# A change to a kernel

A Trainium2 kernel in raw Bass. Each change is traced through the code before it is run; then its result is given, and at the end why.

## The inputs

From the reference program:

~~~python
D_MODEL = 1024
BATCH = 1
SEQ = 256
DEPTH = 1
CHUNK = 64
PLE_DIM = 256
RMS_EPS = 1e-6
LN_EPS = 1e-5
SGU_HEADS = 8
SGU_HEAD_DIM = 128
SGU_WIDTH = SGU_HEADS * SGU_HEAD_DIM
SGU_LEN = 128
SSM_HEADS = 16
SSM_HEAD_DIM = 64
SSM_INNER = SSM_HEADS * SSM_HEAD_DIM
SSM_GROUPS = 4
SSM_STATE = 128
SSM_CONV = 4
SSD_CHUNK = 128
SSM_CONV_DIM = SSM_INNER + 2 * SSM_GROUPS * SSM_STATE
N_EXPERTS = 32
TOP_K = 4
D_FF_EXPERT = 1024
SWIGLU_LIMIT = 7.0
SWIGLU_ALPHA = 1.702
MOE_BLOCK = 256
OFF_U = 0
OFF_V = OFF_U + SGU_WIDTH
OFF_Z = OFF_V + SGU_WIDTH
OFF_XBC = OFF_Z + SSM_INNER
OFF_DT = OFF_XBC + SSM_CONV_DIM
OFF_GA = OFF_DT + SSM_HEADS
OFF_GB = OFF_GA + D_MODEL
IN_PROJ_DIM = OFF_GB + D_MODEL
kernel_name = "hybrid_sgu_ssd_moe_streaming_block"
_drawn_inputs = setup_inputs
def setup_inputs(seed: int = 0) -> dict:
    key = jax.random.key(seed)
    ks = iter(jax.random.split(key, 40))
    def nrm(shape, scale):
        return jax.random.normal(next(ks), shape, jnp.float32) * scale
    def gain(shape):
        return 1.0 + nrm(shape, 0.05)
    L = DEPTH
    dt0 = jnp.exp(jax.random.uniform(next(ks), (L, SSM_HEADS), jnp.float32)
                  * (math.log(0.1) - math.log(0.001)) + math.log(0.001))
    dt_bias = dt0 + jnp.log(-jnp.expm1(-dt0))
    a_log = jnp.log(jax.random.uniform(next(ks), (L, SSM_HEADS), jnp.float32, 1.0, 16.0))
    return {
        "x": nrm((BATCH, SEQ, D_MODEL), 1.0),
        "p": nrm((L, BATCH, SEQ, PLE_DIM), 1.0),
        "mix_norm": gain((L, D_MODEL)),
        "w_in": nrm((L, D_MODEL, IN_PROJ_DIM), D_MODEL ** -0.5),
        "sgu_ln_g": gain((L, SGU_WIDTH)),
        "sgu_ln_b": nrm((L, SGU_WIDTH), 0.02),
        "sgu_w": nrm((L, SGU_HEADS, SGU_LEN, SGU_LEN), SGU_LEN ** -0.5),
        "sgu_b": 1.0 + nrm((L, SGU_HEADS, SGU_LEN), 0.1),
        "conv_w": nrm((L, SSM_CONV, SSM_CONV_DIM), SSM_CONV ** -0.5),
        "conv_b": nrm((L, SSM_CONV_DIM), 0.02),
        "dt_bias": dt_bias,
        "a_log": a_log,
        "d_skip": 1.0 + nrm((L, SSM_HEADS), 0.1),
        "ssm_norm": gain((L, SSM_INNER)),
        "w_branch_a": nrm((L, SGU_WIDTH, D_MODEL), SGU_WIDTH ** -0.5),
        "w_branch_b": nrm((L, SSM_INNER, D_MODEL), SSM_INNER ** -0.5),
        "w_out": nrm((L, D_MODEL, D_MODEL), D_MODEL ** -0.5),
        "ffn_norm": gain((L, D_MODEL)),
        "w_router": nrm((L, D_MODEL, N_EXPERTS), D_MODEL ** -0.5),
        "b_router": nrm((L, N_EXPERTS), 0.01),
        "w1": nrm((L, N_EXPERTS, D_MODEL, 2 * D_FF_EXPERT), D_MODEL ** -0.5),
        "b1": nrm((L, N_EXPERTS, 2 * D_FF_EXPERT), 0.01),
        "w2": nrm((L, N_EXPERTS, D_FF_EXPERT, D_MODEL), D_FF_EXPERT ** -0.5),
        "b2": nrm((L, N_EXPERTS, D_MODEL), 0.01),
        "ple_norm": gain((L, D_MODEL)),
        "w_ple_gate": nrm((L, D_MODEL, D_MODEL), D_MODEL ** -0.5),
        "w_ple_proj": nrm((L, PLE_DIM, D_MODEL), PLE_DIM ** -0.5),
        "final_norm": gain((D_MODEL,)),
    }
def setup_inputs(seed=0):
    import zlib
    import numpy as np
    out = dict(_drawn_inputs(seed))
    spreads = {}
    factors = {'sgu_ln_b': 3.396, 'b1': 8.0, 'b2': 8.0, 'ple_norm': 7.762}
    for name, (base, spread) in spreads.items():
        noise = np.random.default_rng([zlib.crc32(name.encode()), seed]).standard_normal(out[name].shape)
        drawn = base * np.exp(spread * noise) if base else spread * noise
        out[name] = __import__('jax').numpy.asarray(drawn.astype(out[name].dtype))
    for name, factor in factors.items():
        out[name] = (out[name] * factor).astype(out[name].dtype)
    return out
~~~

## The kernel

This version passes the check below. Parts that the changes do not touch are left out, as marked.

~~~python
from contextlib import ExitStack
import concourse.bass as bass
from concourse import mybir
FP32 = mybir.dt.float32
FP32R = mybir.dt.float32r
I32 = mybir.dt.int32
ALU = mybir.AluOpType
ACT = mybir.ActivationFunctionType
AX = mybir.AxisListType
P = 128
D = 1024
TOKENS = 256
TT = TOKENS // P
KT = D // P
W = 512
HALVES = D // W
CHUNK = 64
SGU_HEADS = 8
HEADS = 16
# ... lines 20 to 26 left out
PLE = 256
E = 32
TOPK = 4
F = 1024
# ... lines 31 to 35 left out
OFF_U, OFF_V, OFF_Z, OFF_XBC = 0, D, 2 * D, 3 * D
OFF_DT = OFF_XBC + CONV_TILES * P
OFF_GA = OFF_DT + HEADS
OFF_GB = OFF_GA + D
SLOTS = 64
OVF = TOKENS * TOPK // SLOTS
RW1, RW2 = 2, 4
W1C, W2C = KT // RW1, KT // RW2
NCH = W1C + W2C
# ... lines 45 to 50 stand in the diff
WEIGHTS = [("xbc", b, j) for b in range(4) for j in range(2)]
WEIGHTS += [(n, b, kh) for n in NATURAL for b in range(2) for kh in range(2)]
HALF_OF = {name: i for i, name in enumerate(WEIGHTS)}
NB = 4
FIRST_WA = HALF_OF["wa", 0, 0]
SPLIT = HALF_OF["pg", 0, 0]
def unit_order():
    two = [(a, b) for a in range(TT) for b in range(2)]
    nat = lambda n: [(n, b, t) for b in range(HALVES) for t in range(TT)]
# ... lines 60 to 70 left out
    u += nat("z")
    u += [("state", h) for h in range(2)]
    u += [("yd", 0, 0), ("yd", 0, 1), ("yd", 1, 0), ("yo", 0), ("yd", 1, 1), ("yo", 1)]
# ... lines 74 to 83 stand in the diff
BANKS = 8
# ... lines 85 to 87 left out
def build(nc, x_in, p_in, mix_norm, w_in, sgu_ln_g, sgu_ln_b, sgu_w, sgu_b, conv_w, conv_b, dt_bias,
# ... lines 89 to 91 left out
    with ctx:
        def sb(name, shape, dt=FP32):
            return ctx.enter_context(nc.sbuf_tensor(name, shape, dt))
        def sem(name):
            return ctx.enter_context(nc.semaphore(name))
        def alias(name, at, shape, dt=FP32R):
# ... lines 98 to 101 left out
        X_AT, HT_AT = 0, TT * D * 4
        BLK_AT = HT_AT + KT * TOKENS * 4
        RING_AT = BLK_AT + NB * HALF * 4
        CHUNK_BYTES = 2 * F * 4
# ... lines 106 to 109 left out
        a_hi = alias("a_hi", X_AT, [P, KT, TOKENS])
        a_lo = alias("a_lo", HT_AT, [P, KT, TOKENS])
        b_hi = alias("b_hi", RING_AT + 6 * CHUNK_BYTES, [P, KT, TOKENS])
        b_lo = alias("b_lo", RING_AT + 7 * CHUNK_BYTES, [P, KT, TOKENS])
# ... lines 114 to 124 left out
        wring = sb("wring", [P, RING, 2 * F])
        xbcT = sb("xbcT", [P, CONV_TILES, TOKENS])
        vz = sb("vz", [P, 2, TT * D])
        u = sb("u", [P, TT, D])
        ga = sb("ga", [P, TT, D])
        gb = sb("gb", [P, TT, D])
# ... lines 131 to 139 left out
        wr = sb("wr", [P, KT, E])
# ... lines 141 to 166 left out
        def chunk(i, a=0, n=2 * F):
            return wring[:, i, a:a + n]
# ... lines 169 to 175 stand in the diff
        cbm = chunk(4, 512, 1024).rearrange("p (c g q) -> p c g q", c=TT, g=GROUPS)
# ... lines 177 to 183 left out
        ln_g, ln_b = chunk(10, 0, D), chunk(10, D, D)
        sgu_nat = chunk(11, 0, D).rearrange("p (g s) -> p g s", g=SGU_HEADS)
# ... lines 186 to 205 stand in the diff
        act_p = g_sb
        actT = xc[:, 2048:2560]
        y_sb = xc[:, 2560:3072]
        sel = xc[:, 3072:3200].rearrange("p (t s) -> p t s", t=TT)
        selg = xc[:, 3200:3456].rearrange("p (t s) -> p t s", t=TT)
        selgT = xc[:, 3456:3712].rearrange("p (t s) -> p t s", t=TT)
# ... lines 212 to 214 left out
        def table(at, n, rows=P):
# ... lines 216 to 219 left out
        gateT = table(832, TOKENS, E)
# ... lines 221 to 231 left out
        ecnt = table(1736, 4, E)
# ... lines 233 to 235 left out
        banks = [ctx.enter_context(nc.psum_tensor(f"bank{i}", [P, W], FP32)) for i in range(BANKS)]
        ACC = [[banks[t * 2 + dh] for dh in range(2)] for t in range(TT)]
        GLU, LIN, YB, TB = banks[4:8]
# ... lines 239 to 247 left out
        row_half_used = sem("row_half_used")
        wdt_high = sem("wdt_high")
        wdt_low = sem("wdt_low")
        act_high = sem("act_high")
# ... lines 252 to 258 left out
        b2_loaded = sem("b2_loaded")
        fnorm_loaded = sem("fnorm_loaded")
        pg_loaded = [sem(f"pg_loaded{i}") for i in range(4)]
        ovf_loaded = [sem(f"ovf_loaded{i}") for i in range(NCH)]
        b1_high = sem("b1_high")
        b1_low = sem("b1_low")
        wpp_loaded = sem("wpp_loaded")
        p_loaded = sem("p_loaded")
# ... lines 267 to 270 left out
        xn_done = sem("xn_done")
# ... lines 272 to 277 stand in the diff
        conv_done = sem("conv_done")
# ... lines 279 to 293 left out
        y_done = sem("y_done")
        yssq_done = sem("yssq_done")
# ... lines 296 to 298 left out
        merged = sem("merged")
# ... lines 300 to 309 left out
        chunk_used = sem("chunk_used")
# ... lines 311 to 320 left out
        y_copied = sem("y_copied")
        selT_filled = sem("selT_filled")
        selT_done = sem("selT_done")
# ... lines 324 to 327 left out
        acc_done = sem("acc_done")
# ... lines 329 to 349 left out
        def bank_of(name):
            return banks[UNIT[name] % BANKS]
        def wait_filled(eng, name):
            i = UNIT[name]
            eng.wait_ge(filled[i % BANKS], i // BANKS + 1)
        def wait_empty(eng, name):
            i = UNIT[name]
            if i >= BANKS:
                eng.wait_ge(drained[i % BANKS], i // BANKS)
        def wait_taken(eng, *names):
            for name in names:
                i = UNIT[name]
                eng.wait_ge(drained[i % BANKS], i // BANKS + 1)
        def all_of(kind):
            return [n for n in UNITS if n[0] == kind]
        def full(name):
            return filled[UNIT[name] % BANKS]
        def empty(name):
            return drained[UNIT[name] % BANKS]
# ... lines 369 to 384 left out
        def seg4(ap):
            return ap.rearrange("p (a b) -> p a b", b=P)
# ... lines 387 to 390 left out
        def _(sp):
# ... lines 392 to 404 left out
            def load(dst, src, done):
                sp.dma_start(dst, src).then_inc(done, 16)
# ... lines 407 to 436 left out
            def load_chunk(g):
                sp.dma_start(slots[g % NSLOT], chunk_src(g // NCH, g % NCH)).then_inc(loaded[g % NSLOT], 16)
            for i in range(NB, SPLIT):
                weights_used(sp, i - NB)
                load_half(i)
                if i == HALF_OF["gb", 0, 0]:
# ... lines 443 to 455 stand in the diff
                    load_chunk(3)
            for t in range(TT):
                load(x[:, t, :], x_in[0, t * P:(t + 1) * P, :], x_reloaded)
            sp.wait_ge(merged, 4)
# ... lines 460 to 462 left out
            wait_filled(sp, ("wo", 0, 1))
            load_chunk(4)
            load_chunk(5)
            sp.wait_ge(b1_low, 2)
            load(b2_all, b2[0], b2_loaded)
            wait_filled(sp, ("wo", 1, 1))
            for g in range(6, NSLOT):
                load_chunk(g)
# ... lines 471 to 488 stand in the diff
            n = sp.value_load(n_extra[0:1, 0:1], min_val=0, max_val=OVF - 1)
            with sp.If(n > 0):
                sp.wait_ge(ovf_dve, 5)
                with sp.Fori(0, n) as q:
                    e = sp.value_load(ids[0:1, bass.ds(q, 1)], min_val=0, max_val=E - 1)
                    for c in range(NCH):
                        sp.wait_ge(chunk_used, NCH * q + (NCH * E + max(0, c - 3)))
                        sp.dma_start(slots[OVF_SLOTS[c]], chunk_src(e, c)).then_inc(ovf_loaded[c], 16)
# ... lines 497 to 503 left out
        def _(pool):
# ... lines 505 to 519 left out
            def subtract(dst, raw, hi, done):
# ... lines 521 to 537 left out
        def _(pe):
            mm = nc.tensor.matmul
            def transposes(name, parts):
                wait_empty(pe, name)
                bank = bank_of(name)
                for i, part in enumerate(parts):
                    k, m = part.shape
                    last = nc.tensor.transpose(bank[0:m, i * P:i * P + k], part, ident[0:k, 0:k])
                last.then_inc(full(name), 1)
            def dense(name, lhsT, rhs):
                wait_empty(pe, name)
                n = len(lhsT)
                for k in range(n):
                    last = mm(bank_of(name)[:, :], lhsT[k], rhs[k], start=(k == 0), stop=(k == n - 1))
                last.then_inc(full(name), 1)
            def three(out, lhs, rhs, start, stop):
# ... lines 554 to 560 stand in the diff
                    for kh in range(2):
# ... lines 562 to 567 stand in the diff
                                last = three(bank_of((kind, b, t))[:, :], (hi[:, k, cols], lo[:, k, cols]),
                                             (high(i)[:, kk * W:(kk + 1) * W], blk_lo[:, i % NB, kk * W:(kk + 1) * W]),
# ... lines 570 to 577 stand in the diff
            pe.wait_ge(mix_loaded, 16)
            for h in range(HALVES):
# ... lines 580 to 611 left out
            for t in range(TT):
                for k in range(KT):
                    cols, heads = slice(t * P, (t + 1) * P), slice(k * HEADS, (k + 1) * HEADS)
# ... lines 615 to 702 left out
            wait_taken(pe, *all_of("yaT"))
            natural("wa", b_hi, b_lo, [0])
            pe.wait_ge(yb_done, 2)
            for t in range(TT):
# ... lines 707 to 728 stand in the diff
            def logits(t, h):
                wait_taken(pe, ("fT", t, h))
                for k in range(4 * h, 4 * h + 4):
# ... lines 732 to 752 stand in the diff
            rank = bank_of(name)
            mm(rank[:, 0:2 * E], strict[:], mask.rearrange("p t e -> p (t e)"), start=True, stop=False, skip_group_check=True)
            mm(rank[:, E:2 * E], ones[:], mask[:, 0, :], start=False, stop=True, skip_group_check=True)
            mm(rank[:, 2 * E:3 * E], ones[:], mask[:, 0, :], start=False, stop=False, skip_group_check=True)
            mm(rank[:, 2 * E:3 * E], ones[:], mask[:, 1, :], start=False, stop=True,
               skip_group_check=True).then_inc(full(name), 1)
# ... lines 759 to 765 left out
            def scatter(wait):
                wait()
                for t in range(TT):
                    for dh in range(2):
                        last = mm(ACC[t][dh][:, :], selgT[dh * SLOTS:(dh + 1) * SLOTS, t, :],
                                  y_sb[dh * SLOTS:(dh + 1) * SLOTS, :], start=False, stop=True, skip_group_check=True)
                return last
# ... lines 773 to 776 left out
            def streamed(j, r, i=0, **kind):
                def arrived(c):
# ... lines 779 to 785 stand in the diff
                    for kk in range(RW1):
# ... lines 787 to 792 left out
                    last.then_inc(chunk_used, 1)
# ... lines 794 to 796 left out
                for g, bank in enumerate((GLU, LIN)):
                    last = mm(bank[:, :], esel[:, :], b1_pair[:, g * W:(g + 1) * W], start=False, stop=True,
                              skip_group_check=True)
                last.then_inc(hid_filled, 1)
                def ready():
                    pe.wait_ge(sel_done, j + 2)
                    if not first:
                        pe.wait_ge(y_copied, j)
# ... lines 805 to 810 left out
                else:
                    pe.wait_ge(selT_done, j)
                if last_one:
                    scatter(lambda: None)
                pe.wait_ge(actv_done, j + 1)
# ... lines 816 to 832 stand in the diff
                for c in range(W2C):
                    arrived(W1C + c)
                    for kk in range(RW2):
                        for dh in range(2):
                            last = mm(YB[dh * SLOTS:(dh + 1) * SLOTS, :], actT[:, kk * P + c * SLOTS:kk * P + (c + 1) * SLOTS],
                                      at(W1C + c)[:, kk * D + dh * W:kk * D + (dh + 1) * W],
                                      start=(c == 0 and kk == 0), stop=(c == W2C - 1 and kk == RW2 - 1))
# ... lines 840 to 845 stand in the diff
                last = nc.tensor.transpose(TB[0:E, t * P:(t + 1) * P], gj[:, t, 0:E], ident[:])
            last.then_inc(gateT_filled, 1)
            def first_ready():
                pe.wait_ge(sel_done, 1)
# ... lines 850 to 862 stand in the diff
                    last = mm(TB[0:E, 0:1], mask[:, t, :], ones[:, 0:1], start=(t == 0), stop=(t == TT - 1))
                last.then_inc(ovf_mm, 1)
                pe.wait_ge(ovf_dve, 1)
                mm(TB[0:E, 1:2], upper[0:E, 0:E], ecnt[:, 1:2], start=True, stop=True).then_inc(ovf_mm, 1)
# ... lines 867 to 877 left out
                mm(TB[0:1, 448:448 + OVF], row_id[:], onehot[0:E, E:E + OVF], start=True, stop=True).then_inc(ovf_mm, 1)
                pe.wait_ge(ovf_dve, 5)
# ... lines 880 to 893 stand in the diff
                    for i in range(4):
# ... lines 895 to 897 left out
            def gate(b, t, kh, to, at=0, n=W):
                pe.wait_ge(pg_low, 2 * b + kh + 1)
                pe.wait_ge(tail_low, TT * kh + t + 1)
                for k in range(4 * kh, 4 * kh + 4):
                    cols, tokens = slice(k * W + at, k * W + at + n), slice(t * P, (t + 1) * P)
# ... lines 903 to 918 left out
        def _(act):
            fn = nc.scalar.activation
            def split(i, parts=range(2)):
                act.wait_ge(blk_loaded[i % NB], 16 * (i // NB + 1))
                if i < XBC_HALVES:
                    for c in parts:
                        fn(column_half(high(i), c), column_half(blk[:, i % NB, :], c), ACT.Copy).then_inc(blk_high, 1)
                else:
                    fn(high(i), blk[:, i % NB, :], ACT.Copy).then_inc(blk_high, 1)
# ... lines 928 to 949 left out
            def high_parts(kind, dst):
                for t in range(TT):
                    for h in range(2):
                        name = (kind, t, h)
                        wait_filled(act, name)
                        fn(dst[:, 4 * h:4 * h + 4, t * P:(t + 1) * P], seg4(bank_of(name)[:, :]),
                           ACT.Copy).then_inc(act_high, 1)
# ... lines 957 to 979 left out
            def split_ahead(kind, b):
                for kh in range(2):
                    i = HALF_OF[kind, b, kh] + NB - 1
                    if i < SPLIT:
                        split(i)
            def natural(kind, func, dst):
                for b in range(HALVES):
                    if kind in NATURAL:
                        split_ahead(kind, b)
                    for t in range(TT):
                        wait_filled(act, (kind, b, t))
                        fn(dst[:, t, b * W:(b + 1) * W], bank_of((kind, b, t))[:, :], func).then_inc(empty((kind, b, t)), 1)
            def copy(name, dst, src=None):
                wait_filled(act, name)
                fn(dst, bank_of(name)[:, :] if src is None else src, ACT.Copy).then_inc(empty(name), 1)
# ... lines 995 to 1029 left out
            for b in range(HALVES):
                if b:
                    split_ahead("ga", b)
                for t in range(TT):
                    name = ("ga", b, t)
                    wait_filled(act, name)
                    fn(ga[:, t, b * W:(b + 1) * W], bank_of(name)[:, :], ACT.Sigmoid).then_inc(empty(name), 1)
            high_parts("yaT", b_hi)
            natural("gb", ACT.Sigmoid, gb)
            split_ahead("wa", 0)
# ... lines 1040 to 1058 stand in the diff
                    half = x[:, t, b * W:(b + 1) * W]
                    if b + t:
                        act.wait_ge(x1_sq, TT * b + t)
                    fn(x1_junk, half, ACT.Square, accum_out=ssq1[:, t, b:b + 1]).then_inc(x1_sq, 1)
                    if b + t == HALVES:
                        act.wait_ge(x1_sq, TT * HALVES)
# ... lines 1065 to 1068 left out
                    fn(xp[:, t, b * W:(b + 1) * W].rearrange("p (c k q) -> p c q k", k=RW1, q=P),
                       half.rearrange("p (c q k) -> p c q k", k=RW1, q=P), ACT.Copy).then_inc(xp_done, 1)
            fn(table_out[:, 1:2], ones[:, 0:1], ACT.Exp)
            act.wait_ge(neg_max, 1)
# ... lines 1073 to 1079 stand in the diff
                fn(sig_sb, g_sb, ACT.Sigmoid, scale=ALPHA).then_inc(msig_done, 1)
            def take_y(j):
                act.wait_ge(chunk_used, NCH * j + NCH)
                fn(y_sb, YB[:, :], ACT.Copy).then_inc(y_copied, 1)
            def gate_high(b, kh):
                act.wait_ge(pg_loaded[2 * b + kh], 16)
                act.wait_ge(chunk_used, NCH * E - NSLOT + 3 + b)
# ... lines 1087 to 1094 stand in the diff
            take_y(E - 1)
            act.wait_ge(extra_done, 1)
            n = act.value_load(n_extra[0:1, 0:1], min_val=0, max_val=OVF - 1)
            with act.If(n > 0):
# ... lines 1099 to 1110 stand in the diff
                for t in range(TT):
# ... lines 1112 to 1117 left out
            fn(rstd2[:], ssq[:], ACT.Sqrt, bias=eps[:], scale=1.0 / D).then_inc(x2_root, 1)
# ... lines 1119 to 1152 left out
        def _(dve):
# ... lines 1154 to 1156 left out
            def link(ins):
                steps[0] += 1
                ins.then_inc(dve_step, 1)
                dve.wait_ge(dve_step, steps[0])
            osteps = [0]
            def olink(ins):
                osteps[0] += 1
                ins.then_inc(ovf_step, 1)
                dve.wait_ge(ovf_step, osteps[0])
# ... lines 1166 to 1169 left out
            def low_parts(kind, hi, lo, n):
                for t in range(TT):
                    for h in range(2):
                        n += 1
                        dve.wait_ge(act_high, n)
                        cols = (slice(None), slice(4 * h, 4 * h + 4), slice(t * P, (t + 1) * P))
                        name = (kind, t, h)
                        tt(lo[cols], seg4(bank_of(name)[:, :]), hi[cols].bitcast(FP32),
                           ALU.subtract).then_inc(empty(name), 1)
            def weight_low(*halves):
                for i in halves:
                    dve.wait_ge(blk_high, rounded(i))
                    tt(blk_lo[:, i % NB, :], blk[:, i % NB, :], high(i).bitcast(FP32), ALU.subtract).then_inc(nat_low, 1)
# ... lines 1183 to 1339 left out
            def y_take(c, hf):
                name = ("yd", c, hf)
                cols = xs[:, c, hf * W:(hf + 1) * W]
# ... lines 1343 to 1371 left out
            def gate_a(b):
                for t in range(TT):
                    name = ("wa", b, t)
                    cols = ga[:, t, b * W:(b + 1) * W]
                    wait_filled(dve, name)
                    tt(cols, cols, bank_of(name)[:, :], ALU.mult).then_inc(empty(name), 1)
            weight_low(31, 32)
            gate_a(0)
            low_parts("ybT", a_hi, a_lo, 8)
# ... lines 1381 to 1397 stand in the diff
                cols = x[:, t, b * W:(b + 1) * W]
                wait_filled(dve, name)
                tt(cols, cols, bank_of(name)[:, :], ALU.add).then_inc(empty(name), 1)
            def residual_T(t, h):
                name = ("fT", t, h)
                wait_filled(dve, name)
                cp(hT[:, 4 * h:4 * h + 4, t * P:(t + 1) * P], seg4(bank_of(name)[:, :])).then_inc(empty(name), 1)
# ... lines 1405 to 1440 left out
            rank = bank_of(name)
# ... lines 1442 to 1448 left out
            def take_gathered():
                tt(xgT, YB[:, :].rearrange("p (k s) -> p k s", k=KT),
                   fgain[:, :].unsqueeze(2).to_broadcast([P, KT, SLOTS]), ALU.mult).then_inc(xg_done, 1)
            select(0)
            dve.wait_ge(gateT_filled, 1)
            cp(gateT, TB[0:E, 0:TOKENS]).then_inc(gateT_done, 1)
            cp(cnt, rank[0:1, 2 * E:3 * E]).then_inc(empty(("rank",)), 1)
            for r in range(4):
                rows = slice(r * E, (r + 1) * E)
# ... lines 1458 to 1463 stand in the diff
                link(stt(cov, cnt, float(m * SLOTS), cov, ALU.is_gt, ALU.add))
            link(nc.vector.reduce_sum(cnt[:, 0:1], cov, AX.X))
            cp(n_extra[:], cnt[:, 0:1]).then_inc(extra_done, 1)
            def expert(j, last_one=False):
                if not last_one:
                    select(j + 1)
                ts(esel[:, :], halves[:], onehot[:, bass.ds(j, 1)], None, ALU.mult)
                for t in range(TT):
                    last = ts(selg[:, t, :], slot_id[:], rj[:, t, bass.ds(j, 1)], gj[:, t, bass.ds(j, 1)],
                              ALU.is_equal, ALU.mult)
                last.then_inc(aux_done, 1)
                dve.wait_ge(hid_filled, j + 1)
                ts(g_sb, GLU[:, :], LIMIT, None, ALU.min).then_inc(g_done, 1)
                ts(lin_sb, LIN[:, :], LIMIT, -LIMIT, ALU.min, ALU.max).then_inc(loop_step, 1)
                dve.wait_ge(loop_step, 2 * j + 1)
                stt(act_sb, lin_sb, 1.0, g_sb, ALU.add, ALU.mult).then_inc(loop_step, 1)
                dve.wait_ge(loop_step, 2 * j + 2)
                dve.wait_ge(msig_done, j + 1)
                tt(act_p.rearrange("s (k p) -> s p k", k=RW2), act_sb.rearrange("s (p k) -> s p k", k=RW2),
                   sig_sb.rearrange("s (p k) -> s p k", k=RW2), ALU.mult).then_inc(actv_done, 1)
                if not last_one:
                    dve.wait_ge(gathered, j + 2)
                    take_gathered()
                dve.wait_ge(actT_filled, j + 1)
                cp(actT, TB[:, :]).then_inc(actT_done, 1)
                dve.wait_ge(selT_filled, j + 1)
                cp(selgT.rearrange("p t s -> p (t s)"), (GLU if last_one else TB)[:, 0:TT * P]).then_inc(selT_done, 1)
# ... lines 1491 to 1502 left out
            with dve.If(n > 0):
# ... lines 1504 to 1523 left out
                cp(ids[:], TB[0:1, 448:448 + OVF]).then_inc(ovf_dve, 1)
                dve.wait_ge(ovf_dve, 5)
                select(E)
                dve.wait_ge(gathered, E + 1)
# ... lines 1528 to 1533 stand in the diff
                    dve.wait_ge(acc_done, TT if h else t + 1)
                    tt(cols, cols, ACC[t][h][:, :], ALU.add).then_inc(x2_done, 1)
            for h in range(2):
                for t in range(TT):
                    cols = (slice(None), slice(4 * h, 4 * h + 4), slice(t * P, (t + 1) * P))
                    dve.wait_ge(tail_high, TT * h + t + 1)
                    tt(b_lo[cols], seg4(banks[4 + TT * h + t][:, :]), b_hi[cols].bitcast(FP32),
                       ALU.subtract).then_inc(tail_low, 1)
# ... lines 1542 to 1545 left out
            tt(ssq[:], ssq2[:, :, 0], ssq2[:, :, 1], ALU.add).then_inc(x2_sum, 1)
            dve.wait_ge(x2_root, 1)
            nc.vector.reciprocal(rstd2[:], rstd2[:]).then_inc(x2_rstd, 1)
# ... lines 1549 to 1555 stand in the diff
            embedded(0, 0, W, 1)
# ... lines 1557 to 1559 left out
            tt(sg[:, 1, 0:W], x[:, 1, 0:W], fnorm[:, 0:W], ALU.mult).then_inc(spread_done, 1)
            dve.wait_ge(x3_sq, 2)
            ts(part3[:, 0:1], ssq3[:, 0, 0:1], 1.0 / D, RMS_EPS, ALU.mult, ALU.add).then_inc(x3_part, 1)
# ... lines 1563 to 1599 left out
~~~

## The check

Each version is built for the chip and then run in the instruction-level simulator with its race detector on. The run must end, and the outputs must be finite and agree with the reference within bounds. A version can fail by a data race, a semaphore race, a deadlock, NaN or inf, wrong values, a read of memory that it has not written, or a refusal by the build. The simulator fills memory that was never written with NaN and refuses most reads of bytes that still belong to an earlier tile.

## Change 1, to the kernel above

~~~diff
--- before.py
+++ after.py
@@ -45,6 +45,9 @@
 RING = 2 * NCH
 NSLOT = 9
 GROUP = 3
+LOOPED = 21
+EMBED_AT = {24: (0, 0), 25: (0, 1), 26: (1, 0), 27: (1, 1)}
+BIAS_AT = {22: 0, 23: 1}
 OVF_SLOTS = (0, 1, 2, 8, 0, 1)
 HALF = KT * TOKENS
 NATURAL = ("v", "u", "z", "ga", "gb", "wa", "wb", "wo", "pg")
@@ -74,10 +77,10 @@
     u += nat("ga") + [("yaT", t, h) for t, h in two] + nat("gb")
     u += [("wa", 0, t) for t in range(TT)] + [("ybT", t, h) for t, h in two] + [("wa", 1, t) for t in range(TT)]
     u += nat("wb")
-    u += [("pT",)] + [("pp", 0, t) for t in range(TT)]
-    u += [("mT", t, h) for t, h in two] + [("pp", 1, 0)] + nat("wo")
+    u += [("mT", t, 0) for t in range(TT)] + [("wo", 0, t) for t in range(TT)]
+    u += [("mT", t, 1) for t in range(TT)] + [("wo", 1, t) for t in range(TT)]
     u += [("fT", t, h) for h in range(2) for t in range(TT)]
-    u += [("logit",), ("pp", 1, 1), ("rank",)]
+    u += [("logit",), ("pT",), ("rank",)]
     return u
 UNITS = unit_order()
 UNIT = {name: i for i, name in enumerate(UNITS)}
@@ -169,7 +172,7 @@
         v, z = (vz[:, i, :].rearrange("p (t n) -> p t n", t=TT) for i in range(2))
         def pair(ap):
             return ap.rearrange("p a n -> p (a n)")
-        slots = [pair(wring[:, 0:2, :]), pair(wring[:, 2:4, :]), pair(wring[:, 4:6, :]), pair(vz[:, :, :]),
+        slots = [pair(wring[:, 4:6, :]), pair(wring[:, 0:2, :]), pair(wring[:, 2:4, :]), pair(vz[:, :, :]),
                  pair(wring[:, 8:10, :]), pair(blk[:, 0:2, :]), pair(wring[:, 10:12, :]), pair(blk[:, 2:4, :]),
                  pair(wring[:, 6:8, :])]
         bnat = chunk(4, 0, 512).rearrange("p (g n) -> p g n", g=GROUPS)
@@ -186,20 +189,21 @@
         sgu_wT = chunk(11, D, D).rearrange("p (g s) -> p g s", g=SGU_HEADS)
         def flat(t):
             return t[:, :, :].rearrange("p a b -> p (a b)")
-        yproj = u
         xc = flat(xbcT)
-        wpp = xc[:, 0:TT * D].rearrange("p (k n) -> p k n", k=PLE // P)
+        wpp = u[:, :, :]
         sg = xc[:, 0:TT * D].rearrange("p (t n) -> p t n", t=TT)
         sq_junk = xc[:, 2 * D:2 * D + W]
         x1_junk = xc[:, 3072:3072 + W]
         pg = [slots[3], slots[4]]
-        pT = xc[:, 2048:2560].rearrange("p (k t) -> p k t", k=PLE // P)
+        pT = [xc[:, 3840:4096], flat(wr)]
         p_nat = xc[:, 2560:3072].rearrange("p (t n) -> p t n", t=TT)
         ssm_gain = xc[:, 3072:4096].rearrange("p (g n) -> p g n", g=GROUPS)
         mix_row = z[0:1, 0, :]
         fnorm = slots[7][:, 0:D]
         b2_all = gb[0:E, 0, :]
         b1_raw = gb[:, 0, :]
+        def yproj(t, b):
+            return u[:, t, 0:W] if b else gb[:, 0, t * W:(t + 1) * W]
         xp = ga
         xn = ga
         g_sb, sig_sb, lin_sb, act_sb = (xc[:, i * W:(i + 1) * W] for i in range(4))
@@ -272,6 +276,11 @@
         wr_scaled = sem("wr_scaled")
         x1_sq = sem("x1_sq")
         x1_part = sem("x1_part")
+        pT_done = sem("pT_done")
+        acc_zeroed = sem("acc_zeroed")
+        embed_filled = sem("embed_filled")
+        embed_done = sem("embed_done")
+        ovf_scattered = sem("ovf_scattered")
         x1_root = sem("x1_root")
         xp_done = sem("xp_done")
         tap_done = sem("tap_done")
@@ -443,13 +452,13 @@
                     wait_filled(sp, ("yo", 1))
                     load(ssm_gain.rearrange("p g n -> p (g n)"), vec(ssm_norm), ssm_loaded)
                     load(p_nat, p_in[0, 0].rearrange("(t p) n -> p t n", p=P), p_loaded)
+                if i == HALF_OF["gb", 0, 0]:
+                    sp.wait_ge(y_done, TT)
+                    load_chunk(0)
                 if i in (FIRST_WA + 1, FIRST_WA + 3):
-                    load_chunk((i - FIRST_WA) // 2)
-                if i == FIRST_WA + NB + 1:
-                    sp.wait_ge(y_done, TT)
-                    load_chunk(2)
-                if i == HALF_OF["wb", 0, 0]:
-                    sp.wait_ge(yssq_done, TT)
+                    load_chunk((i - FIRST_WA) // 2 + 1)
+                if i == HALF_OF["wa", 0, 0]:
+                    wait_filled(sp, ("yaT", 1, 1))
                     load(wpp, w_ple_proj[0].rearrange("(k p) n -> p k n", p=P), wpp_loaded)
                 if i == HALF_OF["wb", 1, 0]:
                     wait_filled(sp, ("ybT", 1, 1))
@@ -471,18 +480,26 @@
             for g in range(NSLOT, 2 * NCH):
                 sp.wait_ge(chunk_used, g - NSLOT + 1)
                 load_chunk(g)
-            with sp.Fori(0, (E - 2) // GROUP) as i:
+            with sp.Fori(0, (E - 2) // GROUP - 1) as i:
                 for r in range(GROUP):
                     for c in range(NCH):
                         g = NCH * (2 + r) + c
                         slot = g % NSLOT
                         sp.wait_ge(chunk_used, NCH * GROUP * i + (g - NSLOT + 1))
                         sp.dma_start(slots[slot], chunk_src(GROUP * i + (2 + r), c)).then_inc(loaded[slot], 16)
-            for b in range(HALVES):
-                sp.wait_ge(chunk_used, NCH * E - NSLOT + b + 1)
-                for kh in range(2):
-                    src = w_ple_gate[0, kh * W:(kh + 1) * W, b * W:(b + 1) * W].rearrange("(k p) n -> p k n", p=P)
-                    load(pg[b][:, kh * HALF:(kh + 1) * HALF].rearrange("p (k n) -> p k n", n=W), src, pg_loaded[2 * b + kh])
+            def load_gate(b, kh):
+                src = w_ple_gate[0, kh * W:(kh + 1) * W, b * W:(b + 1) * W].rearrange("(k p) n -> p k n", p=P)
+                load(pg[b][:, kh * HALF:(kh + 1) * HALF].rearrange("p (k n) -> p k n", n=W), src, pg_loaded[2 * b + kh])
+            for g in range(NCH * (E - GROUP), NCH * E):
+                if g == NCH * E - 1:
+                    sp.wait_ge(chunk_used, NCH * E - NSLOT + 1)
+                    load_gate(0, 0)
+                sp.wait_ge(chunk_used, g - NSLOT + 1)
+                load_chunk(g)
+            load_gate(0, 1)
+            sp.wait_ge(chunk_used, NCH * E - NSLOT + 2)
+            load_gate(1, 0)
+            load_gate(1, 1)
             sp.wait_ge(chunk_used, NCH * E - NSLOT + 5)
             load(fnorm, final_norm.partition_broadcast(P), fnorm_loaded)
             sp.wait_ge(extra_done, 1)
@@ -554,7 +571,7 @@
                 mm(out, lhs[1], rhs[0], start=start, stop=False)
                 mm(out, lhs[0], rhs[0], start=False, stop=False)
                 return mm(out, lhs[0], rhs[1], start=False, stop=stop)
-            def natural(kind, hi, lo, blocks=range(HALVES), between=None):
+            def natural(kind, hi, lo, blocks=range(HALVES), between=None, ready=None, after=None):
                 for b in blocks:
                     for t in range(TT):
                         wait_empty(pe, (kind, b, t))
@@ -562,6 +579,8 @@
                         i = HALF_OF[kind, b, kh]
                         pe.wait_ge(nat_low, i - XBC_HALVES + 1)
                         for t in range(TT):
+                            if ready is not None:
+                                ready(kh, t)
                             for kk in range(4):
                                 k = 4 * kh + kk
                                 cols = slice(t * P, (t + 1) * P)
@@ -570,8 +589,11 @@
                                              k == 0, k == KT - 1)
                             if kh == 1:
                                 last.then_inc(full((kind, b, t)), 1)
+                            if kh == 0 and t == TT - 1:
+                                last.then_inc(row_half_used, 1)
+                            if after is not None:
+                                after(b, kh, t)
                         if kh == 0:
-                            last.then_inc(row_half_used, 1)
                             if between is not None:
                                 between()
             pe.wait_ge(consts, 1)
@@ -707,22 +729,15 @@
                 for h in range(2):
                     transposes(("ybT", t, h), [z[:, t, (4 * h + i) * P:(4 * h + i + 1) * P] for i in range(4)])
             natural("wa", b_hi, b_lo, [1])
+            def merged_rows(h):
+                for t in range(TT):
+                    pe.wait_ge(merged, TT * h + t + 1)
+                    transposes(("mT", t, h), [ga[:, t, (4 * h + i) * P:(4 * h + i + 1) * P] for i in range(4)])
+            def after_wb(b, kh, t):
+                if (b, kh, t) == (1, 0, 1):
+                    merged_rows(0)
             wait_taken(pe, *all_of("ybT"))
-            natural("wb", a_hi, a_lo)
-            pe.wait_ge(p_loaded, 16)
-            transposes(("pT",), [p_nat[:, t, k * P:(k + 1) * P] for k in range(2) for t in range(TT)])
-            pe.wait_ge(wpp_loaded, 16)
-            wait_taken(pe, ("pT",))
-            def embed(b, t):
-                dense(("pp", b, t), [pT[:, k, t * P:(t + 1) * P] for k in range(2)],
-                      [wpp[:, k, b * W:(b + 1) * W] for k in range(2)])
-            embed(0, 0)
-            embed(0, 1)
-            for t in range(TT):
-                pe.wait_ge(merged, TT + t + 1)
-                for h in range(2):
-                    transposes(("mT", t, h), [ga[:, t, (4 * h + i) * P:(4 * h + i + 1) * P] for i in range(4)])
-            embed(1, 0)
+            natural("wb", a_hi, a_lo, after=after_wb)
             def residual(t, h):
                 wait_taken(pe, ("wo", h, t))
                 transposes(("fT", t, h), [x[:, t, (4 * h + i) * P:(4 * h + i + 1) * P] for i in range(4)])
@@ -732,21 +747,26 @@
                     last = mm(bank_of(("logit",))[:, t * E:(t + 1) * E], hT[:, k, t * P:(t + 1) * P], wr[:, k, :],
                               start=(t == 0 and k == 0), stop=(k == KT - 1), skip_group_check=True)
                 return last
-            def first_half():
-                for t in range(TT):
-                    residual(t, 0)
-            wait_taken(pe, *all_of("mT"))
-            natural("wo", b_hi, b_lo, [0])
-            natural("wo", b_hi, b_lo, [1], first_half)
-            pe.wait_ge(wr_scaled, 1)
-            wait_empty(pe, ("logit",))
+            def taken(kh, t):
+                wait_taken(pe, ("mT", t, kh))
+            def after_wo(b, kh, t):
+                if (b, kh, t) == (0, 0, 0):
+                    merged_rows(1)
+                if (b, kh, t) == (1, 0, 1):
+                    for r in range(TT):
+                        residual(r, 0)
+                if (b, kh, t) == (1, 1, 0):
+                    pe.wait_ge(wr_scaled, 1)
+                    wait_empty(pe, ("logit",))
+                    for r in range(TT):
+                        logits(r, 0)
+            natural("wo", b_hi, b_lo, ready=taken, after=after_wo)
             residual(0, 1)
-            logits(0, 0)
             residual(1, 1)
-            logits(1, 0)
             logits(0, 1)
             logits(1, 1).then_inc(full(("logit",)), 1)
-            embed(1, 1)
+            pe.wait_ge(p_loaded, 16)
+            transposes(("pT",), [p_nat[:, t, k * P:(k + 1) * P] for k in range(2) for t in range(TT)])
             name = ("rank",)
             wait_empty(pe, name)
             pe.wait_ge(mask_done, 1)
@@ -779,7 +799,7 @@
                     g = NCH * r + c
                     pe.wait_ge(loaded[g % NSLOT], 16 * (NCH * GROUP // NSLOT) * i + 16 * (g // NSLOT + 1))
                 expert(j, lambda c: slots[(NCH * r + c) % NSLOT], arrived, **kind)
-            def expert(j, at, arrived, first=False, last_one=False):
+            def expert(j, at, arrived, first=False, last_one=False, extra=None, alone=False):
                 pe.wait_ge(xg_done, j + 1)
                 for c in range(W1C):
                     arrived(c)
@@ -816,17 +836,14 @@
                 for i in range(RW2):
                     last = nc.tensor.transpose(TB[:, i * P:(i + 1) * P], act_p[:, i * P:(i + 1) * P], ident[:])
                 last.then_inc(actT_filled, 1)
-                if first:
-                    pe.wait_ge(b2_loaded, 16)
-                    wait_taken(pe, ("wo", 1, 1), ("logit",), ("pp", 1, 1), ("rank",))
-                    for t in range(TT):
-                        for dh in range(2):
-                            mm(ACC[t][dh][:, :], gateT[:, t * P:(t + 1) * P], b2_all[:, dh * W:(dh + 1) * W],
-                               start=True, stop=True)
+                if first or alone:
+                    pass
                 elif last_one:
                     selected(GLU)
                 else:
                     scatter(lambda: None)
+                if extra is not None:
+                    extra()
                 if not last_one:
                     pe.wait_ge(xg_done, j + 2)
                 pe.wait_ge(actT_done, j + 1)
@@ -840,6 +857,10 @@
                     last.then_inc(chunk_used, 1)
                 if not last_one:
                     selected(TB)
+                if alone:
+                    pe.wait_ge(y_copied, j + 1)
+                    pe.wait_ge(selT_done, j + 1)
+                    scatter(lambda: None).then_inc(ovf_scattered, 1)
             pe.wait_ge(gate_done, 1)
             wait_taken(pe, ("fT", 1, 1))
             for t in range(TT):
@@ -850,13 +871,42 @@
                 pe.wait_ge(xp_done, 2 * HALVES)
                 wait_taken(pe, ("fT", 0, 1))
             gather(first_ready)
+            def second_bias(dh):
+                pe.wait_ge(b2_loaded, 16)
+                for t in range(TT):
+                    mm(ACC[t][dh][:, :], gateT[:, t * P:(t + 1) * P], b2_all[:, dh * W:(dh + 1) * W],
+                       start=False, stop=True, skip_group_check=True)
+            def embed(b, t):
+                pe.wait_ge(wpp_loaded, 16)
+                pe.wait_ge(pT_done, 1)
+                for k in range(PLE // P):
+                    last = mm(LIN[:, :], pT[k][:, t * P:(t + 1) * P], wpp[:, k, b * W:(b + 1) * W],
+                              start=(k == 0), stop=(k == PLE // P - 1))
+                last.then_inc(embed_filled, 1)
             streamed(0, 0, first=True)
-            with pe.Fori(0, (E - 2) // GROUP) as i:
+            pe.wait_ge(acc_zeroed, 1)
+            with pe.Fori(0, LOOPED // GROUP) as i:
                 for r in range(1, GROUP + 1):
                     streamed(GROUP * i + r, r, i)
-            streamed(E - 1, E - 1, last_one=True)
+            for j in range(LOOPED + 1, E - 1):
+                extra = None
+                if j in BIAS_AT:
+                    extra = lambda: second_bias(BIAS_AT[j])
+                if j in EMBED_AT:
+                    extra = lambda: embed(*EMBED_AT[j])
+                if j - 1 in EMBED_AT:
+                    pe.wait_ge(embed_done, list(EMBED_AT).index(j - 1) + 1)
+                streamed(j, j, extra=extra)
             pe.wait_ge(extra_done, 1)
             n = pe.value_load(n_extra[0:1, 0:1], min_val=0, max_val=OVF - 1)
+            streamed(E - 1, E - 1, last_one=True)
+            pe.wait_ge(y_copied, E)
+            pe.wait_ge(selT_done, E)
+            for t in range(TT):
+                for dh in range(2):
+                    last = mm(ACC[t][dh][:, :], selgT[dh * SLOTS:(dh + 1) * SLOTS, t, :],
+                              y_sb[dh * SLOTS:(dh + 1) * SLOTS, :], start=False, stop=True, skip_group_check=True)
+                last.then_inc(acc_done, 1)
             with pe.If(n > 0):
                 pe.wait_ge(selT_done, E)
                 for t in range(TT):
@@ -880,14 +930,7 @@
                 pe.wait_ge(y_copied, E)
                 gather(lambda: pe.wait_ge(sel_done, E + 1))
                 with pe.Fori(0, n) as q:
-                    expert(q + E, lambda c: slots[OVF_SLOTS[c]], lambda c: pe.wait_ge(ovf_loaded[c], 16 * q + 16))
-            pe.wait_ge(y_copied, n + E)
-            pe.wait_ge(selT_done, n + E)
-            for t in range(TT):
-                for dh in range(2):
-                    last = mm(ACC[t][dh][:, :], selgT[dh * SLOTS:(dh + 1) * SLOTS, t, :],
-                              y_sb[dh * SLOTS:(dh + 1) * SLOTS, :], start=False, stop=True, skip_group_check=True)
-                last.then_inc(acc_done, 1)
+                    expert(q + E, lambda c: slots[OVF_SLOTS[c]], lambda c: pe.wait_ge(ovf_loaded[c], 16 * q + 16), alone=True)
             for h in range(2):
                 for t in range(TT):
                     pe.wait_ge(x2_done, TT * h + t + 1)
@@ -1040,19 +1083,19 @@
             high_parts("ybT", a_hi)
             split_ahead("wa", 1)
             split_ahead("wb", 0)
-            split_ahead("wb", 1)
-            def embed(b, t):
-                copy(("pp", b, t), yproj[:, t, b * W:(b + 1) * W])
-            copy(("pT",), pT, bank_of(("pT",))[:, :].rearrange("p (k t) -> p k t", k=2))
-            split_ahead("wo", 0)
-            embed(0, 0)
-            embed(0, 1)
-            high_parts("mT", b_hi)
-            embed(1, 0)
+            def merged_high(h):
+                for t in range(TT):
+                    name = ("mT", t, h)
+                    wait_filled(act, name)
+                    fn(b_hi[:, 4 * h:4 * h + 4, t * P:(t + 1) * P], seg4(bank_of(name)[:, :]), ACT.Copy).then_inc(act_high, 1)
+            merged_high(0)
+            split(HALF_OF["wo", 0, 1])
+            merged_high(1)
+            split(HALF_OF["wo", 1, 0])
+            split(HALF_OF["wo", 1, 1])
             act.wait_ge(b1_loaded, 16 * 4)
             fn(b1_pair[:, :], b1_raw, ACT.Copy).then_inc(b1_high, 1)
             fn(table_out[:, 0:1], ones[:, 0:1], ACT.Sqrt)
-            wait_taken(act, *all_of("mT"))
             for b in range(HALVES):
                 for t in range(TT):
                     wait_taken(act, ("wo", b, t))
@@ -1073,7 +1116,11 @@
             for t in range(TT):
                 last = fn(ex[:, t, :], lg[:, t, 0:E], ACT.Exp, bias=ngm[:, t:t + 1])
             last.then_inc(lexp_done, 1)
-            embed(1, 1)
+            name = ("pT",)
+            wait_filled(act, name)
+            for k in range(PLE // P):
+                last = fn(pT[k], bank_of(name)[:, k * TOKENS:(k + 1) * TOKENS], ACT.Copy)
+            last.then_inc(pT_done, 1)
             fn(table_out[:, 2:3], ones[:, 0:1], ACT.Sigmoid)
             def gated(j):
                 act.wait_ge(g_done, j + 1)
@@ -1087,8 +1134,15 @@
                 for k in range(4 * kh, 4 * kh + 4):
                     gain = paramT[:, ROWS["ple"] + k:ROWS["ple"] + k + 1]
                     fn(pg_hi[b][:, k * W:(k + 1) * W], pg[b][:, k * W:(k + 1) * W], ACT.Copy, scale=gain).then_inc(pg_high, 1)
-            with act.Fori(0, E - 1) as j:
+            with act.Fori(0, LOOPED + 1) as j:
                 gated(j)
+                take_y(j)
+            for j in range(LOOPED + 1, E - 1):
+                gated(j)
+                if j in EMBED_AT:
+                    b, t = EMBED_AT[j]
+                    act.wait_ge(embed_filled, list(EMBED_AT).index(j) + 1)
+                    fn(yproj(t, b), LIN[:, :], ACT.Copy).then_inc(embed_done, 1)
                 take_y(j)
             gated(E - 1)
             gate_high(0, 0)
@@ -1099,12 +1153,12 @@
                 with act.Fori(0, n) as q:
                     gated(q + E)
                     take_y(q + E)
-            gate_high(0, 1)
             for h in range(2):
                 for t in range(TT):
                     act.wait_ge(tail_filled, TT * h + t + 1)
                     fn(b_hi[:, 4 * h:4 * h + 4, t * P:(t + 1) * P], seg4(banks[4 + TT * h + t][:, :]),
                        ACT.Copy).then_inc(tail_high, 1)
+            gate_high(0, 1)
             gate_high(1, 0)
             gate_high(1, 1)
             for h in range(2):
@@ -1381,17 +1435,28 @@
             weight_low(33, 34)
             gate_a(1)
             wait_taken(dve, *all_of("wa"))
-            for name in all_of("wb"):
-                _, b, t = name
-                if t == 0:
-                    weight_low(35 + 2 * b, 36 + 2 * b)
-                cols = slice(b * W, (b + 1) * W)
-                wait_filled(dve, name)
-                tt(gb[:, t, cols], gb[:, t, cols], bank_of(name)[:, :], ALU.mult).then_inc(empty(name), 1)
-                wait_taken(dve, name)
-                tt(ga[:, t, cols], ga[:, t, cols], gb[:, t, cols], ALU.add).then_inc(merged, 1)
-            weight_low(39)
-            low_parts("mT", b_hi, b_lo, 12)
+            def merge(b):
+                for t in range(TT):
+                    name = ("wb", b, t)
+                    cols = slice(b * W, (b + 1) * W)
+                    wait_filled(dve, name)
+                    tt(gb[:, t, cols], gb[:, t, cols], bank_of(name)[:, :], ALU.mult).then_inc(empty(name), 1)
+                    wait_taken(dve, name)
+                    tt(ga[:, t, cols], ga[:, t, cols], gb[:, t, cols], ALU.add).then_inc(merged, 1)
+            def merged_low(h, n):
+                for t in range(TT):
+                    name = ("mT", t, h)
+                    cols = (slice(None), slice(4 * h, 4 * h + 4), slice(t * P, (t + 1) * P))
+                    dve.wait_ge(act_high, n + t + 1)
+                    tt(b_lo[cols], seg4(bank_of(name)[:, :]), b_hi[cols].bitcast(FP32), ALU.subtract).then_inc(empty(name), 1)
+            weight_low(35)
+            merge(0)
+            weight_low(36)
+            merged_low(0, 12)
+            merge(1)
+            weight_low(37)
+            merged_low(1, 14)
+            weight_low(38, 39)
             dve.wait_ge(x_reloaded, 16 * TT)
             def residual(b, t):
                 name = ("wo", b, t)
@@ -1458,6 +1523,11 @@
                 cp(onehot[rows, 0:E], ident[rows, rows])
             dve.wait_ge(gathered, 1)
             take_gathered()
+            dve.wait_ge(pT_done, 1)
+            for t in range(TT):
+                for dh in range(2):
+                    last = nc.vector.memset(ACC[t][dh][:, :], 0.0)
+            last.then_inc(acc_zeroed, 1)
             wait_taken(dve, ("rank",))
             link(ts(cov, cnt, float(SLOTS), None, ALU.is_gt))
             for m in (2, 3):
@@ -1528,6 +1598,8 @@
                 take_gathered()
                 with dve.Fori(0, n) as q:
                     expert(q + E)
+                dve.wait_ge(ovf_scattered, n)
+                olink(cp(ecnt[:, 0:1], ecnt[:, 1:2]))
             for h in range(2):
                 for t in range(TT):
                     cols = x[:, t, h * W:(h + 1) * W]
@@ -1549,7 +1621,7 @@
             def embedded(t, at, n, i):
                 cols = (slice(None), t, slice(at, at + n))
                 dve.wait_ge(tail_sig, i)
-                link(tt(sg[cols], sg[cols], yproj[cols], ALU.mult))
+                link(tt(sg[cols], sg[cols], yproj(t, at // W)[:, at % W:at % W + n], ALU.mult))
                 tt(x[cols], x[cols], sg[cols], ALU.add).then_inc(x3_done, 1)
             def finish(t, cols):
                 stt(xn[:, t, cols], x[:, t, cols], rstd3[:, t:t + 1], fnorm[:, cols], ALU.mult, ALU.mult).then_inc(out_ready, 1)
~~~

### Trace

1. The hunks, in order.
 - Constants: `LOOPED = 21`, `EMBED_AT`, `BIAS_AT`.
 - `unit_order`: the first `pT`, `pp` and `mT` units are reordered or removed, `mT` is interleaved with `wo`, and the tail becomes logit, pT, rank.
 - `slots`: the first three entries are rotated.
 - Buffers: `wpp` moves to `u`, `pT` to `xc[3840:4096]` and `wr`, `yproj` to half of `u` plus `gb[:,0,:]`.
 - Five new semaphores.
 - SP: chunk 0, wpp, the last experts and the gate loads move.
 - PE: `natural` gains hooks, `mT` rows move inside `wb` and `wo`, and embed moves to experts 24..27. `second_bias` adds into zeroed ACC, and the overflow scatter is moved.
 - ACT: `merged_high`, the splits, the pT copy, unrolled experts and `gate_high` order.
 - DVE: `merge`, `merged_low`, the ACC memset, the overflow tail and the `yproj` reads.

2. Unit numbers come first, since `bank_of` is `banks[UNIT[name] % BANKS]`. Counted from wb(0,0)=0, the old order is wb 0..3, pT 4, pp 5,6, mT 7..10, pp(1,0) 11, wo 12..15, fT 16..19, logit 20, pp(1,1) 21, rank 22. The new order is wb 0..3, mT(.,0) 4,5, wo(0,.) 6,7, mT(.,1) 8,9, wo(1,.) 10,11, fT 12..15, logit 16, pT 17, rank 18. Everything from fT on moves by -4, half of the eight banks.

3. Which banks are these? Lines 60 to 70 are left out, so the base must come from the old waits. Before `start=True` writes to ACC (banks 0..3) the old code waits for `("wo", 1, 1), ("logit",), ("pp", 1, 1), ("rank",)`. Before TB (bank 7) it waits for fT(1,1), and before the gather into YB (bank 6) for fT(0,1). That fits fT = 4,5,6,7, logit 0, pp(1,1) 1, rank 2, wo(1,1) 3. The opposite alignment would put pp(1,1) in LIN, which expert 0 writes with no wait for ACT's copy; the fT waits would also name the wrong banks. The passing code therefore fixes wb(0,0) at bank 4. After the change fT is in 0..3, logit in 4, pT in 5 = LIN, rank in 6 = YB, wo(1,1) in 7 = TB.

4. TB: is bank 7 free for the gateT transposes? `residual(1, 1)` has `wait_taken(pe, ("wo", h, t))` for wo(1,1), its last unit. That closes it, although the fT(1,1) wait beside the transposes now names bank 3.

5. YB: who last reads bank 6 before the gather writes it? Rank is in it. DVE runs `select(0)`, waits for `gateT_filled`, does `cp(gateT, TB...)`, then `cp(cnt, rank[0:1, 2 * E:3 * E]).then_inc(empty(("rank",)), 1)`. PE fills gateT and calls `gather(first_ready)`. The printed waits of `first_ready` are `sel_done` 1, `xp_done` 4 and fT(0,1) taken. The first comes from `select(0)`, which precedes the cnt copy on DVE; the other two are older. Nothing among them waits for the drain of rank. `take_gathered` reads `YB[:, :]`, so the gather targets bank 6 over all its columns. The old ACC wait on rank is removed, and in any case came later than the gather. With `sel_done` at 1, PE may write YB while DVE still has gateT and cnt to copy. The body of `gather`, lines 759 to 765, is left out; on the printed waits the pair is unordered. The Trainium skill's PSUM page says that a TensorE write and a VectorE read in one bank and quadrant at once is a collision, and that guarding must be by bank.

6. LIN: does an independent case exist in bank 5? PE transposes pT there, and ACT copies it with `bank_of(name)[:, k * TOKENS:(k + 1) * TOKENS]` after the exponentials, then raises `pT_done`. PE consumes `pT_done` only in `embed`, at expert 24. Expert 0 waits `xg_done` 1, from DVE's `take_gathered`, which stands before `dve.wait_ge(pT_done, 1)`. DVE's chain reaches ACT through `lexp_done`, raised before the pT copy. Expert 0's LIN matmuls are therefore not ordered after ACT's reads of bank 5. ACT's later `gated(0)` follows the LIN writes and cannot protect them. This is a second unordered pair, and it does not depend on `gather`'s hidden body.

7. ACC: DVE memsets banks 0..3 after its own fT takes, and PE waits `acc_zeroed` before the loop. The matmuls use `start=False`. The PSUM page warns that a matmul without the clearing flag adds where written bits are set and overwrites where they are clear; zero data gives the same answer either way. `second_bias` is an accumulation too, so its place at experts 22 and 23 is harmless. Values close here.

8. The merge schedule, tested for a cycle. `after_wb` at (1,0,1) waits merged 1 and 2; `merge(0)` needs wb(0,.) and is issued after `weight_low(35)`, independent of wb(1,.). wb's kh=1 needs half 35, already lowered. Half 36 is split by ACT through `split_ahead("wb", 0)` and 37 before `merged_high(1)`. wo(0) kh=0 needs 36 and mT(t,0). At (0,0,0) it waits merged 4, which `merge(1)` supplies after wb(1,.) is filled. Halves 38 and 39 follow. Each `wait_empty` refers eight units back: mT(.,0) to ybT, wo(0,.) to wa(1), mT(.,1) to wb(0), wo(1,.) to wb(1). No printed cycle appears.

9. SP chunks. The loop makes (30//3)-1 = 9 trips and covers experts 2..28; the tail covers g = 174..191. Slot 3 is last used by g = 183, so the gate load's wait for 184 is right. Slot 4 is last used by g = 184, and its wait is 185. Overflow slots 0, 1, 2, 8 avoid both. Chunk 0 now uses wring 4:6, which keeps its `y_done` wait. Whether DVE reaches `y_done` without half 25 lies in left-out lines 1343 to 1371; `weight_low` positions there are not visible.

10. Embedding buffers. wpp is loaded into `u` after yaT(1,1) is filled. `yproj(t, 1)` overwrites `wpp[:, t, 0:W]`, read only by embed(0,.), which is finished by experts 24 and 25. `yproj(t, 0)` overwrites `gb[:,0,:]` after `b2_all` was read at 22 and 23. The `embed_done` wait before the next expert protects LIN from its next writes. `wr` is overwritten after the logits that ACT's exponentials depend on. The lambdas run inside the same trip, so `j` is right. Other users of `xc[3840:4096]` may stand in left-out lines 212 to 214.

11. Weighing. Removing four units moved rank from where ACC's protection would cover it into YB, and the new order puts pT in LIN, while the guards still name the old layout. The first conflict met is rank's cnt copy against the gather in bank 6; next is ACT's pT copy against expert 0's LIN matmuls. Both are missing orderings on every schedule, which a race detector reports whatever the actual timing. No printed deadlock precedes them. The forecast is a PSUM data race.

Verdict before the run: it fails with a data race (chance of passing: 12 in 100).

### Result

The version failed with a data race.

~~~text
PsumBankConflict: PSUM bank conflict (core 0): PE WRITE(bank6) and the earlier DVE READ(bank6) both use PSUM bank 6, partitions 0-31, and nothing orders them: the earlier instruction is DVE instruction #279 and engine PE is only synchronized with DVE instructions through #277.
Prior Instruction I-4805 : DVE TensorCopy out=[dt.float32@hT_set+1672:[[2048, 1], [1, 32]]] in=[dt.float32@bank6_set+64:[[512, 1], [1, 32]]]  update:S[drained6]++1
Current Instruction I-2187 :  PE Matmult wait:S[drained2]>=12 out=[dt.float32@bank6_set:[[512, 128], [1, 64]]] in=[dt.float32@xbcT_set+3072:[[4096, 128], [1, 64]], dt.float32@ga_set:[[2048, 128], [1, 128]]] start_tensor_calc=True stop_tensor_calc=False tile_size=(128, 128) tile_position=(0, 0) 
~~~

## Trying a fix

Step 5 found this: DVE #279, the `cnt` copy that raises `drained6`, against the first gather matmul into `YB`, which waits on `drained2` and knows DVE only through #277. A repair can add rank's drain to `first_ready`. Step 6's `LIN` pair needs `pT_done` before expert 0.

~~~diff
--- before.py
+++ after.py
@@ -870,5 +870,5 @@
                 pe.wait_ge(sel_done, 1)
                 pe.wait_ge(xp_done, 2 * HALVES)
-                wait_taken(pe, ("fT", 0, 1))
+                wait_taken(pe, ("fT", 0, 1), ("rank",))
             gather(first_ready)
             def second_bias(dh):
@@ -884,4 +884,5 @@
                               start=(k == 0), stop=(k == PLE // P - 1))
                 last.then_inc(embed_filled, 1)
+            pe.wait_ge(pT_done, 1)
             streamed(0, 0, first=True)
             pe.wait_ge(acc_zeroed, 1)
~~~

Rank's drain puts the gather after the last read of bank 6, and `pT_done` puts expert 0's `LIN` writes after both copies from bank 5. Neither wait closes a cycle: PE fills `gateT` before the first, and pT before the second. No count changes. The remaining risk is a fault that the first one hid: another user of `xc[3840:4096]` in left-out lines, the overflow scatter, or the late gate loads. The printed orderings there hold, so passing is likelier. Chance of passing: 74 in 100.

The patched version passed the check.

The pass confirms that rank's drain orders the gather after the reported read, and it shows no new fault. The patched version was not run on a chip. This is a cure by real waits. The `pT_done` wait was not tested alone, and it holds back all of expert 0, `GLU` matmuls included, though only `LIN` needs it. The kept `("fT", 0, 1)` wait adds nothing, since DVE drains that unit earlier.

## Why change 1 failed

The rule is that the first write under a fixed bank name must be ordered after the last reader of the unit placed in that bank. Before the change the `("fT", 0, 1)` wait covered YB, and the ACC wait, which also named `("pp", 1, 1)`, covered rank in bank 2. After it rank is in bank 6, which is YB, and no wait before the gather names it.

The PSUM page says that a TensorE write and a VectorE read of one bank and quadrant at once raise PSUM_COLLISION and can give wrong data. Nothing orders this pair, so on a chip the `cnt` copy can collide with the gather, or, if it comes after the gather has written its columns, read gathered values in place of the counts (not run).

The trace in hindsight. Step 5 decided it, on bank numbers that step 3 inferred because lines 60 to 70 are left out; the message bears out bank 6 and bank 2, and settles the doubt about `gather`'s left-out body. Step 6's second fault, ACT's pT copy against expert 0 in bank 5, was never reported; the patched version waits for that copy too.

Step 11's "while the guards still name the old layout" is loose wording: the guards name units that fitted the old layout, and those units moved, so `("fT", 0, 1)` resolves to bank 2, no longer YB.

To carry over. When units that rotate over PSUM banks are added, removed or reordered, recompute the bank of each later unit and check that the first write under a fixed bank name is ordered, by its own wait or through others, after the last read of the unit now held there.
